# A change to a kernel

A Trainium2 kernel in raw Bass. Each change is traced through the code before it is run; then its result is given, and at the end why.

## The inputs

From the reference program:

~~~python
D_MODEL = 1024
BATCH = 1
SEQ = 256
DEPTH = 4
N_MIXERS = 3
N_A = (DEPTH + 2) // 3
N_B = (DEPTH + 1) // 3
N_C = DEPTH // 3
EPS = 1e-6
GM_CHUNK = 128
GM_GROUPS = 8
GM_INNER = 2 * D_MODEL
GM_GROUP_DIM = GM_INNER // GM_GROUPS
MLA_HEADS = 8
MLA_Q_RANK = D_MODEL // 4
MLA_KV_RANK = D_MODEL // 8
MLA_NOPE = 128
MLA_ROPE = 64
MLA_V = 128
ROPE_THETA = 10000.0
ATTN_BLOCK = 128
HG_HEADS = 8
HG_DK = 128
HG_DV = D_MODEL // HG_HEADS
HG_CHUNK = 64
FF_DIM = 2816
CONV_W = 3
DEPTH_2 = 2
D_MIX = D_MODEL
GROUP_DIM = 64
W_A = D_MIX // 4
W_SSD = D_MIX // 2
W_CONF = D_MIX - W_A - W_SSD
A_CONV = 3
SSD_HEAD_DIM = 64
SSD_HEADS = W_SSD // SSD_HEAD_DIM
SSD_GROUPS = 2
SSD_STATE = 128
SSD_CONV = 4
SSD_CHUNK = 128
SSD_XBC = W_SSD + 2 * SSD_GROUPS * SSD_STATE
CONF_KERNEL = 31
IN_COLS = 3 * W_A + W_SSD + SSD_XBC + SSD_HEADS + 2 * W_CONF
D_FF = ((8 * D_MODEL // 3 + 127) // 128) * 128
N_EXPERTS = 8
TOP_K = 2
D_FF_EXPERT = 7 * D_MODEL // 2
MOE_BLOCK = 128
EPS_2 = 1e-5
def setup_inputs(seed=0):
    out = dict(first_inputs(seed))
    for name, value in second_inputs(seed + 1).items():
        if name != "x":
            out[name + "_2"] = value
    return out
def setup_inputs(seed=0):
    import zlib
    import numpy as np
    out = dict(_drawn_inputs(seed))
    spreads = {}
    factors = {'conf_ln_g_2': 3.507,
     'conf_ln_b_2': 4.223,
     'norm_final_2': 8.125,
     'mla_q_norm_g': 3.006,
     'ssd_norm_w_2': 3.172,
     'norm_ffn_2': 2.934}
    for name, (base, spread) in spreads.items():
        noise = np.random.default_rng([zlib.crc32(name.encode()), seed]).standard_normal(out[name].shape)
        drawn = base * np.exp(spread * noise) if base else spread * noise
        out[name] = __import__('jax').numpy.asarray(drawn.astype(out[name].dtype))
    for name, factor in factors.items():
        out[name] = (out[name] * factor).astype(out[name].dtype)
    return out
~~~

## The kernel

This version passes the check below. Parts that the changes do not touch are left out, as marked.

~~~python
from contextlib import ExitStack
import concourse.bass as bass
from concourse import mybir
import numpy as np
F32 = mybir.dt.float32
I32 = mybir.dt.int32
ALU = mybir.AluOpType
ACT = mybir.ActivationFunctionType
AX_X = mybir.AxisListType.X
P = 128
TOK = 256
D = 1024
KD = D // P
DEPTH, DEPTH_2 = 4, 2
EPS, EPS_2 = 1e-6, 1e-5
FF = 2816
KF = FF // P
GM_INNER, GM_GROUPS = 2048, 8
KG = GM_INNER // P
HEADS = 8
Q_RANK, KV_RANK, NOPE, ROPE = 256, 128, 128, 64
ATT_SCALE = float((NOPE + ROPE) ** -0.5)
ROPE_THETA = 10000.0
W_A, W_SSD, W_CONF = 256, 512, 256
SSD_HEADS, SSD_GROUPS = 8, 2
CONF_KERNEL = 31
EXPERTS, EF = 8, 3584
KE = EF // P
SLOTS = P
PASSES = EXPERTS + (2 * TOK) // (SLOTS + 1)
LEVELS = [128, 64, 32, 16, 8, 4, 2, 1]
NEG = -1e30
RING = 4
SLAB_TILES = 16
ADA_SLABS = DEPTH * 6 * D // 256
ADA_ACT = 6
SLABS = {
# ... lines 38 to 64 left out
STAGES = [("ada", 0), ("gmlp", 0), ("ffn", 0), ("mla", 1), ("ffn", 1), ("hgrn", 2), ("ffn", 2),
# ... lines 66 to 81 left out
COL, NCOL = column_layout()
CONST = {"mask": 0, "ident": 8 * P, "tri": 9 * P, "neg": 10 * P, "ones": 11 * P, "sel": 13 * P,
         "iota": 21 * P, "prior": 22 * P, "expert": 22 * P + 8}
NCONST = 22 * P + 16
class Count:
    def __init__(self, sem):
        self.sem = sem
        self.seen = {}
        self.made = 0
    def tick(self):
        self.made += 1
        return self.sem
    def own(self, eng):
        eng.wait_ge(self.sem, self.made)
    def wait(self, eng, n=1):
        self.seen[eng] = self.seen.get(eng, 0) + n
        eng.wait_ge(self.sem, self.seen[eng])
    def now(self, eng):
        return self.seen.get(eng, 0)
    def skip(self, eng, n):
        self.seen[eng] = self.seen.get(eng, 0) + n
def build(nc, ins, out, stages=STAGES):
# ... lines 104 to 108 left out
    with ExitStack() as ctx:
        def sb(name, shape, dt=F32):
            return ctx.enter_context(nc.sbuf_tensor(name, shape, dt))
        def sem(name):
            return ctx.enter_context(nc.semaphore(name))
        ring = sb("ring", [P, RING, SLAB_TILES * P])
        X = sb("X", [P, KD, TOK])
        H = sb("H", [P, KD, TOK])
        T = sb("T", [P, KD, TOK])
        C = sb("C", [P, 4, 2, TOK])
        A = sb("A", [P, 32, TOK])
        B = sb("B", [P, 64, TOK])
        R = sb("R", [P, 2, TOK])
        MU = sb("MU", [P, TOK])
# ... lines 123 to 137 left out
        ps = [ctx.enter_context(nc.psum_tensor(f"ps{i}", [P, 512], F32)) for i in range(8)]
# ... lines 139 to 143 left out
        def V(name, i=0, n=1):
            return vec[:, COL[name] + i:COL[name] + i + n]
        def sel(h):
            return con[:, CONST["sel"] + h * P:CONST["sel"] + (h + 1) * P]
# ... lines 148 to 154 left out
        free_act = sem("free_act")
# ... lines 156 to 158 left out
        act_done = Count(sem("act_done"))
        act_pe = Count(sem("act_pe"))
        dve_act = Count(sem("dve_act"))
# ... lines 162 to 176 left out
        CREDIT = 4
        freed = {"act": CREDIT, "dve": CREDIT}
        def norm_of(kind, i):
            if kind == "final_1":
                return 0, None, X, COL["final_g"], None, None
            if kind == "final_2":
                return 1, None, H, COL["norm_final_2"], None, None
            if kind in ("hybrid", "swiglu", "moe"):
                return 1, None, H, COL["norm_mix_2" if kind == "hybrid" else "norm_ffn_2"] + i * KD, None, None
            m = i * 48 + (24 if kind == "ffn" else 0)
            return 0, m, H, COL["ffn_g" if kind == "ffn" else "mix_g"] + i * KD, m + KD, m + 2 * KD
        def run(do):
            for kind, i in stages:
                if kind != "ada":
                    do["norm"](norm_of(kind, i))
                if not kind.startswith("final"):
                    do[kind](i)
# ... lines 194 to 198 left out
        SPP = nu + nd
        EV_PE, EV_ACT, EV_ADD = 6, 4, 4
        h_total = KD * sum(norm_of(kind, i)[2] is H for kind, i in stages if kind != "ada")
        block = ctx.enter_context(nc.Block())
        def bank_uses(name):
            n = SLABS[name][0]
            who = {"gm_in": "act", "mla_a": "act", "mla_qb": "act", "mla_kvb": "act", "hg_in": "act",
                   "hy_in": "act"}.get(name, "dve")
            banks = {"ada": 0, "gm_out": 4, "ff_down": 4, "sw_down": 4, "moe_down": 4, "mla_qb": 12,
                     "mla_kvb": 8}.get(name, n)
            return banks, who
        before, total = {}, dict(freed)
# ... lines 211 to 272 left out
        def _(pe):
            mm = nc.tensor.matmul
            def slab_wait(g, r=0):
                pe.wait_ge(w_ready[g % RING], r * 16 + 16 * (g // RING + 1))
            def banks_back(sec):
                pe.wait_ge(free_act, before[sec]["act"])
                pe.wait_ge(free_dve, before[sec]["dve"])
            def bank_wait(sec, m, r=0):
                _, who = bank_uses(sec[0])
                pe.wait_ge({"act": free_act, "dve": free_dve}[who], r + (before[sec][who] + m - 3))
            def pair(bank, slot, src, n=TOK):
                for j in range(2):
                    for k in range(KD):
                        last = mm(bank[:, j * n:(j + 1) * n], ring[:, slot, k * 256 + j * P:k * 256 + j * P + P],
                                  src[:, k, :], start=(k == 0), stop=(k == KD - 1))
                return last
# ... lines 289 to 305 left out
            def deep_body(sec, src, i, kt, per_tile, r0):
# ... lines 307 to 309 left out
                for m in range(2):
                    pe.wait_ge(free_dve, i * 2 + r0[0] + (before[sec]["dve"] + m - 1))
                    for j in range(2):
                        for part in range(per_tile):
# ... lines 314 to 322 left out
            def gemm_deep(sec, src, kt, per_tile):
                banks_back(sec)
                with pe.Fori(0, 2) as i:
                    deep_body(sec, src, i, kt, per_tile, (0, 0))
            def stat(dst, tiles):
                for k, t in enumerate(tiles):
                    last = mm(dst, ones, t, start=(k == 0), stop=(k == len(tiles) - 1))
                return last
            def norm(_):
                for k in range(KD):
                    if k % 2 == 0:
                        dve_pe.wait(pe)
                    last = mm(ps[4][:, 0:TOK], ones, T[:, k, :], start=(k == 0), stop=(k == KD - 1))
                last.then_inc(pe_done.sem, 1)
            def ada(_):
                with pe.Fori(0, ADA_SLABS // 4) as i:
                    for b in range(4):
                        pe.wait_ge(ada_sum, i * 4 + (b + 1))
                        for j in range(2):
                            last = mm(ps[4][:, bass.ds(i * 8 + (2 * b + j), 1)], C[:, b, 0, j * P:(j + 1) * P],
                                      ones[:, 0:1], start=True, stop=True)
                        last.then_inc(slab_done, 1)
                pe.wait_ge(in_ready, 48)
            def gmlp(i):
                j = i // 3
                h_ready.wait(pe, KD)
                gemm(("gm_in", j), H)
                pe.wait_ge(free_act, before[("gm_out", j)]["act"])
                stat(ps[4][:, 0:TOK], [A[:, KG + k, :] for k in range(KG)]).then_inc(pe_done.sem, 1)
                dve_pe.wait(pe)
                stat(ps[4][:, 256:512], [B[:, k, :] for k in range(KG)]).then_inc(pe_done.sem, 1)
                for q in range(KG // 2):
                    act_pe.wait(pe)
                    if q >= 2:
                        act_pe.wait(pe)
                    for k in range(2):
                        for c in range(2):
                            last = nc.tensor.transpose(ps[4 + q % 2][:, (2 * k + c) * P:(2 * k + c + 1) * P],
                                                       A[:, KG + 2 * q + k, c * P:(c + 1) * P], ident)
                    last.then_inc(pe_done.sem, 1)
                act_pe.wait(pe, 2)
                for q in range(KG // 2):
                    if q >= 2:
# ... lines 366 to 374 left out
            def ffn(i):
                h_ready.wait(pe, KD)
                gemm(("ff_up", i), H)
                g_ready.wait(pe, KF)
                gemm_deep(("ff_down", i), A, KF, 2)
            def swiglu(_):
                h_ready.wait(pe, KD)
                gemm(("sw_up", 0), H)
                pe.wait_ge(free_dve, before[("sw_down", 0)]["dve"])
                gemm_deep(("sw_down", 0), A, KF, 2)
            def mla(i):
# ... lines 386 to 408 left out
                for b in range(4):
                    bank_wait(sec, b)
                    for j in range(2):
                        o = (2 * b + j) * P
                        last = mm(ps[b][:, j * TOK:(j + 1) * TOK], ring[:, g % RING, o:o + P], A[:, 2, :],
                                  start=True, stop=True)
                    last.then_inc(pe_done.sem, 1)
                for b in range(4):
                    bank_wait(sec, 4 + b)
                    t, half = b // 2, b % 2
                    last = mm(ps[b][:, :], A[:, 2, t * P:(t + 1) * P],
                              ring[:, g % RING, 1024 + half * 512:1024 + half * 512 + 512], start=True, stop=True)
                    last.then_inc(slab_done if b == 3 else pe_done.sem, 1)
                pe.wait_ge(free_act, before[("mla_o", 0)]["act"])
                dve_pe.wait(pe)
                def scores(h):
                    for q, (lo, hi) in enumerate([(0, P), (P, 384)]):
                        n = hi - lo
                        mm(ps[h % 2][:, lo:hi], B[:, 8 + h, q * P:(q + 1) * P], A[:, 8 + h, 0:n],
                           start=True, stop=False)
                        last = mm(ps[h % 2][:, lo:hi], B[:, 16 + h, q * P:(q + 1) * P], A[:, 3, 0:n],
                                  start=False, stop=True)
                    last.then_inc(pe_done.sem, 1)
                scores(0)
                for h in range(HEADS):
# ... lines 434 to 440 left out
                    last.then_inc(pe_done.sem, 1)
                    act_pe.wait(pe, 2 if h else 1)
                    pt = T[:, 4 + 2 * (h % 2):6 + 2 * (h % 2), :].rearrange("p a t -> p (a t)")
                    v = B[:, 32:40, :].rearrange("p (t a) c -> p t (a c)", t=2)
                    mm(ps[4 + h % 2][:, 0:TOK], v[:, 0, h * P:(h + 1) * P], pt[:, 0:256], start=True, stop=False)
                    mm(ps[4 + h % 2][:, P:TOK], v[:, 1, h * P:(h + 1) * P], pt[:, 256:384], start=False, stop=True)\
                        .then_inc(pe_done.sem, 1)
                act_pe.wait(pe)
                gemm(("mla_o", 0), B[:, 40:48, :])
            def hgrn(i):
# ... lines 451 to 463 left out
                for n, L in enumerate(LEVELS + [0]):
# ... lines 465 to 468 left out
                    for h in range(HEADS):
                        q, k = (B[:, 32 + h, :], B[:, 40 + h, :]) if L else (A[:, h, :], B[:, h, :])
                        if L == 128:
                            last = mm(ps[4 + h // 4][:, (h % 4) * P:(h % 4 + 1) * P], k[:, 0:P], q[:, P:TOK],
                                      start=True, stop=True)
                        else:
                            for t in range(2):
                                o = (h % 2) * TOK + t * P
                                last = mm(ps[4 + h // 2][:, o:o + P], k[:, t * P:(t + 1) * P],
                                          q[:, t * P:(t + 1) * P], start=True, stop=True)
                    last.then_inc(pe_done.sem, 1)
                dve_pe.wait(pe, 2)
                pe.wait_ge(free_act, before[("hg_in", 0)]["act"] + 16)
                iv = A[:, 24:32, :].rearrange("p (t a) c -> p t (a c)", t=2)
                att = B[:, 48:60, :].rearrange("p a c -> p (a c)").rearrange("p (h c) -> p h c", h=HEADS)
                for h in range(HEADS):
                    o = (h % 2) * TOK
                    mm(ps[h // 2][:, o:o + TOK], iv[:, 0, h * P:(h + 1) * P], att[:, h, 0:TOK],
                       start=True, stop=False)
                    last = mm(ps[h // 2][:, o + P:o + TOK], iv[:, 1, h * P:(h + 1) * P], att[:, h, TOK:384],
                              start=False, stop=True)
                    if h % 2:
                        last.then_inc(pe_done.sem, 1)
                dve_pe.wait(pe)
                for b in range(4):
                    last = mm(ps[4 + b][:, :], ones, B[:, 8 + 2 * b:10 + 2 * b, :], start=True, stop=True)
                last.then_inc(pe_done.sem, 1)
                dve_pe.wait(pe)
                gemm(("hg_o", 0), B[:, 32:40, :])
            def hybrid(i):
                h_ready.wait(pe, KD)
                gemm(("hy_in", i), H)
                dve_pe.wait(pe)
                for n in range(4):
                    last = nc.tensor.transpose(ps[4][:, n * P:(n + 1) * P],
                                               B[:, 20 + n // 2, (n % 2) * P:(n % 2 + 1) * P], ident)
                last.then_inc(pe_done.sem, 1)
                act_pe.wait(pe)
                for t in range(2):
                    for n in range(4):
                        last = nc.tensor.transpose(ps[5 + t][:, n * P:(n + 1) * P],
                                                   B[:, 12 + n, t * P:(t + 1) * P], ident)
                last.then_inc(pe_done.sem, 1)
                pe.wait_ge(free_act, before[("hy_out", i)]["act"])
                for g in range(SSD_GROUPS):
                    dst = ps[2 + g]
                    mm(dst[:, 0:TOK], B[:, 16 + g, 0:P], B[:, 18 + g, 0:TOK], start=True, stop=True)
                    last = mm(dst[:, TOK:384], B[:, 16 + g, P:TOK], B[:, 18 + g, P:TOK], start=True, stop=True)
                last.then_inc(pe_done.sem, 1)
                def spread(h):
                    mm(ps[h % 2][:, 0:TOK], sel(h), B[:, 21, :], start=True, stop=True).then_inc(pe_done.sem, 1)
                spread(0)
                dve_pe.wait(pe)
                for h in range(SSD_HEADS):
                    if h + 1 < SSD_HEADS:
                        spread(h + 1)
                    dve_pe.wait(pe)
                    m = T[:, 4 + 2 * (h % 2):6 + 2 * (h % 2), :].rearrange("p a t -> p (a t)")
                    xd = B[:, 24 + h, :]
                    y = ps[4 + h // 2]
                    mm(y[:, 0:TOK], xd[:, 0:P], m[:, 0:TOK], start=(h % 2 == 0), stop=False)
                    last = mm(y[:, P:TOK], xd[:, P:TOK], m[:, TOK:384], start=False, stop=(h % 2 == 1))
                    if h % 2:
                        last.then_inc(pe_done.sem, 1)
                dve_pe.wait(pe)
                for g in range(SSD_GROUPS):
                    last = stat(ps[0][:, g * TOK:(g + 1) * TOK], [B[:, 48 + 2 * g + k, :] for k in range(2)])
                last.then_inc(pe_done.sem, 1)
                dve_pe.wait(pe)
                stat(ps[1][:, 0:TOK], [A[:, 2 + k, :] for k in range(2)]).then_inc(pe_done.sem, 1)
                dve_pe.wait(pe)
                stat(ps[1][:, TOK:512], [A[:, 4 + k, :] for k in range(2)]).then_inc(pe_done.sem, 1)
                act_pe.wait(pe)
                dve_pe.wait(pe)
                gemm(("hy_out", i), B[:, 56:64, :])
            def moe(_):
# ... lines 545 to 557 left out
                chosen = [passes[:, 0, t, 0:EXPERTS] for t in range(2)]
                mm(ps[6][:, 0:8], tri, chosen[0], start=True, stop=True)
                mm(ps[6][:, 8:16], ones, chosen[0], start=True, stop=False)
                mm(ps[6][:, 8:16], tri, chosen[1], start=False, stop=True)
                mm(ps[6][:, 16:24], ones, chosen[0], start=True, stop=False)
                mm(ps[6][:, 16:24], ones, chosen[1], start=False, stop=True).then_inc(pe_done.sem, 1)
                act_pe.wait(pe)
                pe.wait_ge(dve_moe, 1)
                def gather():
                    for k in range(KD):
                        for t in range(2):
                            last = mm(ps[6 + k // 4][:, (k % 4) * SLOTS:(k % 4 + 1) * SLOTS],
                                      h_tok[:, t, k * P:(k + 1) * P], place[:, t * SLOTS:(t + 1) * SLOTS],
                                      start=(t == 0), stop=(t == 1))
                    last.then_inc(pe_moe, 1)
                gather()
                up, down = ("moe_up", 0), ("moe_down", 0)
                gu, gd, f0 = first_slab[up], first_slab[down], before[up]["dve"]
                pe.wait_ge(plan_ready, 1)
                count = pe.value_load(plan_i[0:1, PASSES:PASSES + 1], min_val=EXPERTS, max_val=PASSES)
                with pe.Fori(0, count) as p:
# ... lines 579 to 606 left out
                    for m in range(4):
                        if m >= 2:
                            pe.wait_ge(dve_add, p * EV_ADD + m)
                        for j in range(2):
                            o = (2 * m + j) * P
                            last = mm(ps[6 + m % 2][:, j * TOK:(j + 1) * TOK], y_slot[:, o:o + P], gplace_t,
                                      start=True, stop=True)
                        last.then_inc(pe_moe, 1)
            pe.wait_ge(con_ready, 16)
# ... lines 616 to 618 left out
        def _(act):
            af = nc.scalar.activation
            def step(ins):
                ins.then_inc(act_step.tick(), 1)
                act_step.own(act)
            def evac(sec, func, dst, count=None, m0=0):
                g0 = first_slab[sec] + m0
                count = count or SLABS[sec[0]][0]
                rounds = count // 4
                s = 0
                if rounds > 1:
                    with act.Fori(0, rounds) as i:
                        for b in range(4):
                            act.wait_ge(slab_done, i * 4 + (g0 + b + 1))
                            af(dst(i * 4 + b), ps[b][:, :], func).then_inc(free_act, 1)
                    s = rounds * 4
                for t in range(s, count):
                    act.wait_ge(slab_done, g0 + t + 1)
                    af(dst(t), ps[t % 4][:, :], func).then_inc(free_act, 1)
            def root(dst, src, n, e=0):
                return af(dst, src, ACT.Sqrt, bias=eps[:, e:e + 1], scale=1.0 / n)
            def tiles(buf, m0=0):
                return lambda m: buf[:, bass.ds(m * 2 + m0, 2), :].rearrange("p a t -> p (a t)")
            def norm(arg):
                e, shift = arg[0], arg[1]
                pe_done.wait(act)
                root(R[:, 0, :], ps[4][:, 0:TOK], D, e).then_inc(act_done.tick(), 1)
                if shift is not None:
                    for k in range(KD):
                        dve_act.wait(act)
                        af(H[:, k, :], T[:, k, :], ACT.Identity, bias=mod[:, shift + k:shift + k + 1])\
                            .then_inc(h_ready.sem, 1)
            def ada(_):
                af(cact[:, :], V("c", 0, KD), ACT.Silu).then_inc(act_done.tick(), 1)
                act_done.own(act)
                with act.Fori(0, ADA_SLABS // 4) as i:
                    for b in range(4):
                        act.wait_ge(w_ready[b], i * 16 + 16)
                        for k in range(ADA_ACT):
                            w = ring[:, b, k * 256:(k + 1) * 256]
                            ins = af(w, w, ACT.Copy, scale=cact[:, k:k + 1])
                        ins.then_inc(ada_scaled, 1)
                act.wait_ge(con_ready, 16)
                act.wait_ge(in_ready, 48)
            def gmlp(i):
# ... lines 664 to 667 left out
                root(R[:, 0, :], ps[4][:, 256:512], GM_INNER).then_inc(act_done.tick(), 1)
                dve_act.wait(act)
                for k in range(KG):
                    ins = af(A[:, KG + k, :], A[:, KG + k, :], ACT.Identity,
                             bias=V("gm_ln_b", j * KG + k), scale=V("gm_ln_g", j * KG + k))
                    if k % 2:
                        ins.then_inc(act_pe.tick(), 1)
                        q = k // 2
                        if q >= 1:
# ... lines 677 to 679 left out
            def copy_vt(q):
                pe_done.wait(act)
                af(B[:, 16 + 2 * q:18 + 2 * q, :].rearrange("p a t -> p (a t)"), ps[4 + q % 2][:, :],
                   ACT.Copy).then_inc(act_pe.tick(), 1)
            def ffn(i):
                sec = ("ff_up", i)
                g0 = first_slab[sec]
                f0 = before[sec]["dve"]
                def one(m, b, i4):
                    act.wait_ge(slab_done, i4 + (g0 + b + 1))
                    act.wait_ge(free_dve, i4 + (f0 + b))
                    for half in range(2):
                        c = m * 8 + (COL["ff_conv"] + i * KF * 8 + half * 4)
                        ins = af(C[:, b % 4, half, :], ps[b % 4][:, half * TOK:(half + 1) * TOK], ACT.Identity,
                                 bias=vec[:, bass.ds(c + 3, 1)], scale=vec[:, bass.ds(c + 2, 1)])
                    ins.then_inc(act_conv, 1)
                    act.wait_ge(free_dve, i4 + (f0 + b + 1))
                    af(C[:, b % 4, 0, :], C[:, b % 4, 0, :], ACT.Silu).then_inc(silu_done.sem, 1)
                with act.Fori(0, KF // 4) as r:
                    for b in range(4):
# ... lines 700 to 702 left out
            def swiglu(_):
                g0 = first_slab[("sw_up", 0)]
                with act.Fori(0, KF // 4) as i:
                    for b in range(4):
                        act.wait_ge(slab_done, i * 4 + (g0 + b + 1))
                        af(C[:, b, 0, :], ps[b][:, 0:TOK], ACT.Silu).then_inc(silu_done.sem, 1)
                for m in range(KF // 4 * 4, KF):
                    act.wait_ge(slab_done, g0 + m + 1)
                    af(C[:, m % 4, 0, :], ps[m % 4][:, 0:TOK], ACT.Silu).then_inc(silu_done.sem, 1)
            def mla(_):
                dve_act.wait(act)
                af(B[:, 60, :], B[:, 60, :], ACT.Sin)
                af(B[:, 61, :], B[:, 61, :], ACT.Sin).then_inc(act_done.tick(), 1)
# ... lines 716 to 720 left out
                for m in range(12):
# ... lines 722 to 725 left out
                    af(B[:, 8 + 2 * m:10 + 2 * m, :].rearrange("p a t -> p (a t)"), ps[m % 4][:, :], ACT.Copy)\
                        .then_inc(free_act, 1)
                g = first_slab[("mla_kvb", 0)]
                for b in range(4):
                    pe_done.wait(act)
                    af(A[:, 8 + 2 * b:10 + 2 * b, :].rearrange("p a t -> p (a t)"), ps[b][:, :], ACT.Copy)\
                        .then_inc(free_act, 1)
                for b in range(4):
                    if b == 3:
# ... lines 735 to 737 left out
                    af(B[:, 32 + 2 * b:34 + 2 * b, :].rearrange("p a t -> p (a t)"), ps[b][:, :], ACT.Copy)\
                        .then_inc(free_act, 1)
                for h in range(HEADS):
                    s = T[:, 2 * (h % 2):2 * (h % 2) + 2, :].rearrange("p a t -> p (a t)")
                    dve_act.wait(act)
                    o = 8 * (h % 2)
                    af(s[:, 0:P], s[:, 0:P], ACT.Exp, bias=small[:, o + 2:o + 3], accum_out=small[:, o + 4:o + 5])
                    af(s[:, P:384], s[:, P:384], ACT.Exp, bias=small[:, o + 3:o + 4],
                       accum_out=small[:, o + 5:o + 6]).then_inc(act_done.tick(), 1)
                    if h + 1 < HEADS:
                        pe_done.skip(act, 1)
                    if h == 0:
                        pe_done.skip(act, 1)
                    pe_done.wait(act)
                    af(T[:, 4 + 2 * (h % 2):6 + 2 * (h % 2), :].rearrange("p a t -> p (a t)")[:, 0:384],
                       ps[2 + h % 2][:, 0:384], ACT.Copy).then_inc(act_pe.tick(), 1)
                    pe_done.wait(act)
                    af(B[:, 40 + h, :], ps[4 + h % 2][:, 0:TOK], ACT.Copy).then_inc(act_pe.tick(), 1)
            def hgrn(_):
                dve_act.wait(act)
                af(lbs[:, 0:4, :], lbs[:, 0:4, :], ACT.Exp).then_inc(act_done.tick(), 1)
                evac(("hg_in", 0), ACT.Copy, tiles(A), count=12)
                act.wait_ge(free_act, before[("hg_in", 0)]["act"] + 12)
                af(A[:, 8:16, :], A[:, 8:16, :], ACT.Sigmoid).then_inc(act_done.tick(), 1)
                g0 = first_slab[("hg_in", 0)] + 12
                iv = A[:, 24:32, :].rearrange("p (t a) c -> p t (a c)", t=2)
                for b in range(4):
                    act.wait_ge(slab_done, g0 + b + 1)
                    af(iv[:, :, b * TOK:(b + 1) * TOK], ps[b][:, :].rearrange("p (t c) -> p t c", t=2), ACT.Copy)\
                        .then_inc(free_act, 1)
                dve_act.wait(act)
                af(B[:, 8:16, :], B[:, 8:16, :], ACT.Ln).then_inc(act_done.tick(), 1)
                for _ in LEVELS:
                    dve_act.wait(act)
                    step(af(B[:, 24:32, :], B[:, 24:32, :], ACT.Abs))
                    af(B[:, 24:32, :], B[:, 24:32, :], ACT.Exp, scale=-1.0).then_inc(act_done.tick(), 1)
                pe_done.skip(act, len(LEVELS) + 1)
                for b in range(4):
                    pe_done.wait(act)
                    af(B[:, 2 * b:2 * b + 2, :].rearrange("p a t -> p (a t)"), ps[b][:, :], ACT.Copy)\
                        .then_inc(free_act, 1)
                af(B[:, 24:32, :], A[:, 16:24, :], ACT.Silu)
                pe_done.wait(act)
                for b in range(4):
                    ins = root(B[:, 16 + 2 * b:18 + 2 * b, :].rearrange("p a t -> p (a t)"), ps[4 + b][:, :], P)
                ins.then_inc(act_done.tick(), 1)
            def hybrid(i):
                evac(("hy_in", i), ACT.Copy, tiles(A))
                dve_act.wait(act)
                step(af(B[:, 20, :], B[:, 20, :], ACT.Exp))
                af(B[:, 20, :], B[:, 20, :], ACT.Ln, bias=ones[:, 0:1])
                af(small[:, 0:1], V("a_log", i), ACT.Exp).then_inc(act_done.tick(), 1)
                pe_done.wait(act)
                af(B[:, 22:24, :].rearrange("p a t -> p (a t)"), ps[4][:, :], ACT.Copy).then_inc(act_done.tick(), 1)
                dve_act.wait(act)
                af(B[:, 12:20, :], B[:, 4:12, :], ACT.Silu).then_inc(act_pe.tick(), 1)
                af(B[:, 40:44, :], A[:, 6:10, :], ACT.Silu)
                af(A[:, 20:22, :], A[:, 20:22, :], ACT.Sigmoid).then_inc(act_done.tick(), 1)
                pe_done.skip(act, 2)
                for h in range(SSD_HEADS):
                    dve_act.wait(act)
                    m = T[:, 4 + 2 * (h % 2):6 + 2 * (h % 2), :].rearrange("p a t -> p (a t)")[:, 0:384]
                    af(m, m, ACT.Exp).then_inc(act_done.tick(), 1)
                pe_done.skip(act, SSD_HEADS + SSD_HEADS // 2)
                pe_done.wait(act)
                root(B[:, 52:54, :].rearrange("p a t -> p (a t)"), ps[0][:, :], 256, 1).then_inc(act_done.tick(), 1)
                pe_done.skip(act, 1)
                pe_done.wait(act)
                root(R[:, 0, :], ps[1][:, TOK:512], W_CONF, 1).then_inc(act_done.tick(), 1)
                dve_act.wait(act)
                for k in range(2):
                    ins = af(B[:, 62 + k, :], A[:, 2 + k, :], ACT.Silu, bias=V("conf_ln_b", i * 2 + k),
                             scale=V("conf_ln_g", i * 2 + k))
                ins.then_inc(act_pe.tick(), 1)
            def moe(_):
                pe_done.skip(act, 1)
                dve_act.wait(act)
                af(small[:, 40:42], small[:, 38:40], ACT.Exp).then_inc(act_done.tick(), 1)
                pe_done.wait(act)
                for n in range(4):
                    ins = af(B[:, 8 + 2 * n:10 + 2 * n, :].rearrange("p a t -> p (a t)"), ps[n][:, :], ACT.Copy)
                ins.then_inc(act_pe.tick(), 1)
                def copy_gathered():
                    for n in range(2):
                        ins = af(B[:, 16 + 2 * n:18 + 2 * n, :].rearrange("p a t -> p (a t)"), ps[6 + n][:, :],
                                 ACT.Copy)
                    ins.then_inc(act_moe, 1)
                pe_done.skip(act, 1)
                act.wait_ge(pe_moe, 1)
                copy_gathered()
                g0 = first_slab[("moe_up", 0)]
                act.wait_ge(plan_ready, 1)
                count = act.value_load(plan_i[0:1, PASSES:PASSES + 1], min_val=EXPERTS, max_val=PASSES)
                with act.Fori(0, count) as p:
                    with act.Fori(0, nu // 4) as i:
                        for b in range(4):
                            act.wait_ge(slab_done, p * SPP + i * 4 + (g0 + b + 1))
                            af(C[:, b, 0, 0:SLOTS], ps[b][:, 0:SLOTS], ACT.Silu).then_inc(silu_done.sem, 1)
                    act.wait_ge(pe_moe, p * EV_PE + 2)
                    copy_gathered()
                    act.wait_ge(pe_moe, p * EV_PE + 3)
                    af(gplace_t, ps[5][:, 256:512], ACT.Copy).then_inc(act_moe, 1)
                    for n in range(2):
# ... lines 841 to 847 left out
        def _(dve):
            tt, ts, stt = nc.vector.tensor_tensor, nc.vector.tensor_scalar, nc.vector.scalar_tensor_tensor
            def step(ins):
                ins.then_inc(dve_step.tick(), 1)
                dve_step.own(dve)
            def wide(ap, n):
                return ap.rearrange("p (o t) -> p o t", o=1).to_broadcast([P, n, TOK])
            def residual(sec, per_bank, gated):
                g0 = first_slab[sec]
                for m in range(4):
# ... lines 858 to 867 left out
                    ins.then_inc(free_dve, 1)
                    dve.wait_ge(free_dve, before[sec]["dve"] + m + 1)
                    square(m)
                squared[0] = True
            squared = [False]
            def square(m):
                xs = X[:, 2 * m:2 * m + 2, :]
                tt(T[:, 2 * m:2 * m + 2, :], xs, xs, ALU.mult).then_inc(dve_pe.tick(), 1)
            def norm(arg):
                _, shift, dst, gain, scale, gate = arg
                pe_done.skip(dve, 1)
                if not squared[0]:
                    for m in range(KD // 2):
                        square(m)
                squared[0] = False
                if shift is not None:
                    stt(out=acol[:, :], in0=mod[:, scale:scale + KD], scalar=1.0, in1=vec[:, gain:gain + KD],
# ... lines 885 to 888 left out
                for k in range(KD):
# ... lines 890 to 893 left out
                    if shift is not None:
                        ins.then_inc(dve_act.tick(), 1)
                    elif dst is X:
                        if k == KD - 1:
# ... lines 898 to 916 left out
            def gmlp(i):
# ... lines 918 to 927 left out
                step(nc.vector.reciprocal(R[:, 0, :], R[:, 0, :]))
                tt(v, v, wide(R[:, 0, :], KG), ALU.mult).then_inc(dve_act.tick(), 1)
                pe_done.skip(dve, KG // 2)
                for q in range(KG // 2):
# ... lines 932 to 937 left out
                    tt(u, u, t, ALU.mult).then_inc(dve_pe.tick(), 1)
                residual(("gm_out", j), 2, True)
            def ffn(i):
                sec = ("ff_up", i)
                def one(m, b, i4):
                    dve.wait_ge(act_conv, i4 + (i * KF + b + 1))
                    for d in (1, 2):
                        for half in range(2):
                            c = m * 8 + (COL["ff_conv"] + i * KF * 8 + half * 4)
                            o = C[:, b % 4, half, d:TOK]
                            ins = stt(out=o, in0=ps[b % 4][:, half * TOK:(half + 1) * TOK - d],
# ... lines 949 to 952 left out
                    ins.then_inc(free_dve, 1)
                    dve.wait_ge(free_dve, i4 + (before[sec]["dve"] + b + 1))
                    dve.wait_ge(silu_done.sem, i4 + (silu_done.now(dve) + b + 1))
                    tt(A[:, bass.ds(m * 1, 1), :], C[:, b % 4, 0:1, :], C[:, b % 4, 1:2, :], ALU.mult)\
# ... lines 957 to 962 left out
                silu_done.skip(dve, KF)
                residual(("ff_down", i), 4, True)
            def swiglu(_):
                s0 = silu_done.now(dve)
                with dve.Fori(0, KF // 4) as i:
                    for b in range(4):
                        dve.wait_ge(silu_done.sem, i * 4 + (s0 + b + 1))
                        tt(A[:, bass.ds(i * 4 + b, 1), :].rearrange("p a t -> p (a t)"), C[:, b, 0, :],
                           ps[b][:, TOK:512], ALU.mult).then_inc(free_dve, 1)
                for m in range(KF // 4 * 4, KF):
                    dve.wait_ge(silu_done.sem, s0 + m + 1)
                    tt(A[:, m, :], C[:, m % 4, 0, :], ps[m % 4][:, TOK:512], ALU.mult).then_inc(free_dve, 1)
                silu_done.skip(dve, KF)
                residual(("sw_down", 0), 4, False)
            def mla(_):
                ang, k, s, c = B[:, 62, :], B[:, 63, :], B[:, 60, :], B[:, 61, :]
# ... lines 979 to 987 left out
                ts(c, k, float(np.pi / 2), None, ALU.add)
                ts(s, ang, V("rope_sign"), None, ALU.mult).then_inc(dve_act.tick(), 1)
                act_done.wait(dve)
                dve.wait_ge(free_act, before[("mla_a", 0)]["act"] + 3)
                tt(B[:, 0:3, :], A[:, 0:3, :], A[:, 0:3, :], ALU.mult).then_inc(dve_pe.tick(), 1)
                tt(B[:, 3, :], A[:, 3, :], c, ALU.mult)
# ... lines 994 to 1001 left out
                ins.then_inc(dve_pe.tick(), 1)
                dve.wait_ge(free_act, before[("mla_qb", 0)]["act"] + 12)
                tt(B[:, 16:24, :], B[:, 16:24, :], wide(c, 8), ALU.mult)
                step(tt(B[:, 24:32, :], B[:, 24:32, :], wide(s, 8), ALU.mult))
                tt(B[:, 16:24, :], B[:, 16:24, :], B[:, 24:32, :], ALU.add).then_inc(dve_pe.tick(), 1)
                pe_done.skip(dve, 1 + 9 + 7)
                for h in range(HEADS):
# ... lines 1009 to 1018 left out
                    step(nc.vector.tensor_reduce(small[:, o + 1:o + 2], s_[:, P:384], AX_X, ALU.max))
                    ts(small[:, o + 2:o + 4], small[:, o:o + 2], -1.0, None, ALU.mult).then_inc(dve_act.tick(), 1)
                    act_done.wait(dve)
                    step(nc.vector.reciprocal(small[:, o + 6:o + 8], small[:, o + 4:o + 6]))
# ... lines 1023 to 1026 left out
                    pe_done.skip(dve, 2)
                residual(("mla_o", 0), 1, True)
            def hgrn(_):
                lb = lbs[:, 0:4, :]
                src = vec[:, COL["hg_lb"]:COL["hg_lb"] + DEPTH * KD].rearrange("p (d k) -> p d k", d=DEPTH)
                step(tt(lbs[:, 4:6, :], src[:, 0:2, :], src[:, 2:4, :], ALU.max))
                step(tt(lbs[:, 4, :], lbs[:, 4, :], lbs[:, 5, :], ALU.max))
                tt(lb, src, lbs[:, 4:5, :].to_broadcast([P, 4, KD]), ALU.subtract).then_inc(dve_act.tick(), 1)
                act_done.wait(dve)
                step(tt(lbs[:, 4:6, :], lbs[:, 0:2, :], lbs[:, 2:4, :], ALU.add))
# ... lines 1037 to 1045 left out
                step(ins)
                ts(B[:, 0:8, :], B[:, 8:16, :], -1.0, 1.0, ALU.mult, ALU.add).then_inc(dve_act.tick(), 1)
                act_done.wait(dve)
                for k in range(KD):
# ... lines 1050 to 1073 left out
                    else:
                        ins = tt(att[:, :, 0:3:2, :], att[:, :, 0:3:2, :], t4, ALU.add)
                        if n == len(LEVELS):
                            ins.then_inc(dve_pe.tick(), 1)
                        else:
                            step(ins)
                for n, L in enumerate(LEVELS):
                    g = 8 * TOK // (2 * L)
                    bv = bc.rearrange("p (g l) -> p g l", l=2 * L)
                    if n:
                        dve_pe.own(dve)
                    tt(dd.rearrange("p (g l) -> p g l", l=2 * L), bv,
                       bv[:, :, L - 1:L].to_broadcast([P, g, 2 * L]), ALU.subtract).then_inc(dve_act.tick(), 1)
                    if n:
                        gather(n - 1)
                    act_done.wait(dve)
                    tt(B[:, 32:40, :], A[:, 0:8, :], B[:, 24:32, :], ALU.mult)
                    tt(B[:, 40:48, :], B[:, 0:8, :], B[:, 24:32, :], ALU.mult).then_inc(dve_pe.tick(), 1)
                gather(len(LEVELS) - 1)
                gather(len(LEVELS))
                dve.wait_ge(free_act, before[("hg_in", 0)]["act"] + 20)
                tt(B[:, 8:16, :], B[:, 0:8, :], B[:, 0:8, :], ALU.mult).then_inc(dve_pe.tick(), 1)
                pe_done.skip(dve, 5)
                act_done.wait(dve)
                step(nc.vector.reciprocal(B[:, 16:24, :], B[:, 16:24, :]))
                step(stt(out=B[:, 0:8, :], in0=B[:, 0:8, :], scalar=V("hg_norm"), in1=B[:, 16:24, :],
                         op0=ALU.mult, op1=ALU.mult))
                tt(B[:, 32:40, :], B[:, 0:8, :], B[:, 24:32, :], ALU.mult).then_inc(dve_pe.tick(), 1)
                residual(("hg_o", 0), 1, True)
            def causal_conv(dst, src, n, col, taps, bias):
                for k in range(n):
                    w = col(k)
                    if bias:
                        ins = ts(dst(k), src(k), vec[:, w + taps - 1:w + taps], vec[:, w + taps:w + taps + 1],
                                 ALU.mult, ALU.add)
                    else:
                        ins = ts(dst(k), src(k), vec[:, w + taps - 1:w + taps], None, ALU.mult)
                for d in range(1, taps):
                    step(ins)
                    for k in range(n):
                        c = col(k) + taps - 1 - d
                        ins = stt(out=dst(k)[:, d:TOK], in0=src(k)[:, 0:TOK - d], scalar=vec[:, c:c + 1],
                                  in1=dst(k)[:, d:TOK], op0=ALU.mult, op1=ALU.add)
                return ins
            def hybrid(i):
                dve.wait_ge(free_act, before[("hy_in", i)]["act"] + SLABS["hy_in"][0])
                step(ts(B[:, 22, :], A[:, 22, :], V("dt_bias", i), None, ALU.add))
                step(ts(B[:, 21, :], B[:, 22, :], -1.0, None, ALU.mult))
                tt(B[:, 20, :], B[:, 21, :], B[:, 22, :], ALU.min).then_inc(dve_act.tick(), 1)
                step(ts(B[:, 22, :], B[:, 22, :], 0.0, None, ALU.max))
                nc.vector.memset(B[:, 24:32, :], 0.0)
                act_done.wait(dve)
                step(tt(B[:, 20, :], B[:, 20, :], B[:, 22, :], ALU.add))
                step(ts(B[:, 23, :], B[:, 20, :], small[:, 0:1], -1.0, ALU.mult, ALU.mult))
                nc.vector.tensor_tensor_scan(B[:, 21, :], ones_wide, B[:, 23, :], 0.0, ALU.mult, ALU.add)\
                    .then_inc(dve_pe.tick(), 1)
                causal_conv(lambda k: B[:, 4 + k, :], lambda k: A[:, 10 + k, :], 8,
                            lambda k: COL["conv_ssd"] + (i * 8 + k) * 5, 4, True).then_inc(dve_act.tick(), 1)
                step(tt(B[:, 0:2, :], A[:, 2:4, :], A[:, 4:6, :], ALU.mult))
                step(causal_conv(lambda k: B[:, 2 + k, :], lambda k: B[:, k, :], 2,
                                 lambda k: COL["conv_a"] + (i * 2 + k) * 3, 3, False))
                tt(B[:, 56:58, :], A[:, 0:2, :], B[:, 2:4, :], ALU.mult)
                act_done.wait(dve)
                act_done.wait(dve)
                pe_done.wait(dve, 2)
                cols = B[:, 22:24, :].rearrange("p a (r c) -> p (a r) c", c=P)
                for h in range(SSD_HEADS):
                    for t in range(2):
                        o = t * P + (h % 2) * 64
                        ins = ts(B[:, 24 + h, o:o + 64], ps[5 + t][:, h * 64:(h + 1) * 64],
                                 cols[:, t, h:h + 1], None, ALU.mult)
                ins.then_inc(dve_pe.tick(), 1)
                pe_done.wait(dve)
                cb = B[:, 32:35, :].rearrange("p a c -> p (a c)").rearrange("p (g c) -> p g c", g=2)
                for g in range(SSD_GROUPS):
                    tt(cb[:, g, 0:P], ps[2 + g][:, 0:P], tri, ALU.mult)
                    nc.vector.tensor_copy(cb[:, g, P:TOK], ps[2 + g][:, P:TOK])
                    ins = tt(cb[:, g, TOK:384], ps[2 + g][:, TOK:384], tri, ALU.mult)
                step(ins)
                for h in range(SSD_HEADS):
                    pe_done.wait(dve, 2 if h >= 3 and h % 2 else 1)
                    m = T[:, 4 + 2 * (h % 2):6 + 2 * (h % 2), :].rearrange("p a t -> p (a t)")[:, 0:384]
                    ts(m[:, 0:TOK], ps[h % 2][:, 0:TOK], cols[:, 2, h:h + 1], 0.0, ALU.subtract, ALU.min)
                    ts(m[:, TOK:384], ps[h % 2][:, P:TOK], cols[:, 3, h:h + 1], 0.0, ALU.subtract, ALU.min)\
                        .then_inc(dve_act.tick(), 1)
                    act_done.wait(dve)
                    tt(m, m, cb[:, h // 4, :], ALU.mult).then_inc(dve_pe.tick(), 1)
                pe_done.wait(dve)
                for p in range(4):
                    ins = stt(out=B[:, 36 + p, :], in0=B[:, 12 + p, :], scalar=V("d_skip", i * 4 + p),
                              in1=ps[4 + p][:, 0:TOK], op0=ALU.mult, op1=ALU.add)
                step(ins)
                step(tt(B[:, 44:48, :], B[:, 36:40, :], B[:, 40:44, :], ALU.mult))
                tt(B[:, 48:52, :], B[:, 44:48, :], B[:, 44:48, :], ALU.mult).then_inc(dve_pe.tick(), 1)
                step(tt(A[:, 18:20, :], A[:, 18:20, :], A[:, 20:22, :], ALU.mult))
                causal_conv(lambda k: A[:, 2 + k, :], lambda k: A[:, 18 + k, :], 2,
                            lambda k: COL["conf_conv"] + (i * 2 + k) * 32, CONF_KERNEL, True)\
                    .then_inc(dve_pe.tick(), 1)
                pe_done.wait(dve, 2)
                step(ts(MU[:, :], ps[1][:, 0:TOK], 1.0 / W_CONF, None, ALU.mult))
                step(tt(A[:, 2:4, :], A[:, 2:4, :], wide(MU[:, :], 2), ALU.subtract))
                tt(A[:, 4:6, :], A[:, 2:4, :], A[:, 2:4, :], ALU.mult).then_inc(dve_pe.tick(), 1)
                act_done.wait(dve)
                step(nc.vector.reciprocal(B[:, 52:54, :], B[:, 52:54, :]))
                for p in range(4):
                    ins = stt(out=B[:, 58 + p, :], in0=B[:, 44 + p, :], scalar=V("ssd_norm", i * 4 + p),
                              in1=B[:, 52 + p // 2, :], op0=ALU.mult, op1=ALU.mult)
                ins.then_inc(dve_pe.tick(), 1)
                pe_done.skip(dve, 1)
                act_done.wait(dve)
                step(nc.vector.reciprocal(R[:, 0, :], R[:, 0, :]))
                tt(A[:, 2:4, :], A[:, 2:4, :], wide(R[:, 0, :], 2), ALU.mult).then_inc(dve_act.tick(), 1)
                residual(("hy_out", i), 1, False)
            def moe(_):
                lg, eq, one, two, l2, gt = [rt[:, n, :, :] for n in range(6)]
# ... lines 1189 to 1191 left out
                def each(col):
                    return col.rearrange("p (t o) -> p t o", o=1).to_broadcast([P, 2, EXPERTS])
                def best(hot, logits, top):
                    step(nc.vector.tensor_reduce(top, logits, AX_X, ALU.max))
                    step(tt(eq, logits, each(top), ALU.is_equal))
                    step(tt(eq, eq, prior, ALU.mult))
                    step(nc.vector.tensor_reduce(pick, eq, AX_X, ALU.max))
                    step(tt(hot, eq, each(pick), ALU.is_equal))
# ... lines 1200 to 1206 left out
                tt(chosen, one, two, ALU.add).then_inc(dve_pe.tick(), 1)
                tt(small[:, 38:40], m2, m1, ALU.subtract).then_inc(dve_act.tick(), 1)
                act_done.wait(dve)
                step(ts(small[:, 42:44], small[:, 40:42], 1.0, None, ALU.add))
# ... lines 1211 to 1236 left out
                def put(dst, what, at):
                    for t in range(2):
                        ins = ts(dst[:, t * SLOTS:(t + 1) * SLOTS], iota, passes[:, 1, t, at],
                                 passes[:, what, t, at], ALU.is_equal, ALU.mult)
                    return ins
                put(place, 0, slice(0, 1)).then_inc(dve_moe, 1)
                f0, s0 = before[("moe_up", 0)]["dve"], silu_done.now(dve)
                dve.wait_ge(plan_ready, 1)
                count = dve.value_load(plan_i[0:1, PASSES:PASSES + 1], min_val=EXPERTS, max_val=PASSES)
# ... lines 1246 to 1263 left out
            for b in range(CREDIT):
                nc.vector.memset(small[:, 48 + b:49 + b], 0.0).then_inc(free_act, 1)
                nc.vector.memset(small[:, 56 + b:57 + b], 0.0).then_inc(free_dve, 1)
            dve.wait_ge(vec_ready, 16)
            run({"norm": norm, "ada": ada, "gmlp": gmlp, "ffn": ffn, "mla": mla, "hgrn": hgrn,
                 "hybrid": hybrid, "swiglu": swiglu, "moe": moe})
def columns(v):
    v = np.ascontiguousarray(v).reshape(-1, P)
    return v.T
def pairs(w):
    n = w.shape[1] // 256
    return w.reshape(KD, P, n, 256).transpose(2, 1, 0, 3).reshape(n, P, KD * 256)
def gate_and_value(w):
    k, n = w.shape
    return w.reshape(k, 2, n // 256, P).transpose(0, 2, 1, 3).reshape(k, n)
def deep(w, tiles):
    parts = w.shape[0] // P // tiles
    return w.reshape(parts, tiles, P, 8, P).transpose(3, 0, 2, 1, 4).reshape(8 * parts, P, tiles * P)
def lay_out(v):
    f = {k: np.asarray(a) for k, a in v.items()}
    def zeros(*shape):
        return np.zeros(shape, np.float32)
# ... lines 1286 to 1317 left out
    def taps(w, b, tiles):
        rows = [w] if b is None else [w, b[None]]
        w = np.concatenate(rows)
        return w.reshape(w.shape[0], tiles, P).transpose(2, 1, 0).reshape(P, -1)
    def padded(x):
        return np.concatenate([x, zeros(P - SSD_HEADS)]).reshape(P, 1)
# ... lines 1324 to 1327 left out
    vectors = {
# ... lines 1329 to 1332 left out
        "final_g": columns(f["final_g"]), "norm_mix_2": columns(f["norm_mix_2"]),
        "conv_a": np.concatenate([taps(w, None, 2) for w in f["conv_a_w_2"]], 1),
        "conv_ssd": np.concatenate([taps(w, b, 8) for w, b in zip(f["conv_ssd_w_2"], f["conv_ssd_b_2"])], 1),
        "dt_bias": np.concatenate([padded(x) for x in f["dt_bias_2"]], 1),
        "a_log": np.concatenate([padded(x) for x in f["a_log_2"]], 1),
# ... lines 1338 to 1345 left out
    }
    assert [(n, COL[n]) for n in vectors] == list(COL.items())
    a["vectors"] = np.concatenate(list(vectors.values()), 1)
    s, t = np.arange(P)[:, None], np.arange(P)[None, :]
# ... lines 1350 to 1362 left out
def kernel(**inputs):
# ... lines 1364 to 1366 left out
    from concourse.bass_utils import run_bass_kernel_spmd as _run
    nc = _bacc.Bacc("TRN2", target_bir_lowering=False, num_devices=1)
    arrays = lay_out(inputs)
    ins = {k: nc.dram_tensor(k, x.shape, _mybir.dt.from_np(x.dtype), kind="ExternalInput").ap()
           for k, x in arrays.items()}
    out = nc.dram_tensor("out", (P, KD, TOK), _mybir.dt.float32, kind="ExternalOutput").ap()
# ... lines 1373 to 1377 left out
~~~

## The check

Each version is built for the chip and then run in the instruction-level simulator with its race detector on. The run must end, and the outputs must be finite and agree with the reference within bounds. A version can fail by a data race, a semaphore race, a deadlock, NaN or inf, wrong values, a read of memory that it has not written, or a refusal by the build. The simulator fills memory that was never written with NaN and refuses most reads of bytes that still belong to an earlier tile.

## Change 1, to the kernel above

~~~diff
--- before.py
+++ after.py
@@ -784,15 +784,15 @@
             def hybrid(i):
                 evac(("hy_in", i), ACT.Copy, tiles(A))
                 dve_act.wait(act)
+                af(B[:, 12:20, :], B[:, 4:12, :], ACT.Silu).then_inc(act_pe.tick(), 1)
+                af(B[:, 40:44, :], A[:, 6:10, :], ACT.Silu)
+                af(A[:, 20:22, :], A[:, 20:22, :], ACT.Sigmoid).then_inc(act_done.tick(), 1)
+                dve_act.wait(act)
                 step(af(B[:, 20, :], B[:, 20, :], ACT.Exp))
                 af(B[:, 20, :], B[:, 20, :], ACT.Ln, bias=ones[:, 0:1])
                 af(small[:, 0:1], V("a_log", i), ACT.Exp).then_inc(act_done.tick(), 1)
                 pe_done.wait(act)
                 af(B[:, 22:24, :].rearrange("p a t -> p (a t)"), ps[4][:, :], ACT.Copy).then_inc(act_done.tick(), 1)
-                dve_act.wait(act)
-                af(B[:, 12:20, :], B[:, 4:12, :], ACT.Silu).then_inc(act_pe.tick(), 1)
-                af(B[:, 40:44, :], A[:, 6:10, :], ACT.Silu)
-                af(A[:, 20:22, :], A[:, 20:22, :], ACT.Sigmoid).then_inc(act_done.tick(), 1)
                 pe_done.skip(act, 2)
                 for h in range(SSD_HEADS):
                     dve_act.wait(act)
@@ -1116,24 +1116,24 @@
                                   in1=dst(k)[:, d:TOK], op0=ALU.mult, op1=ALU.add)
                 return ins
             def hybrid(i):
+                dve.wait_ge(free_act, before[("hy_in", i)]["act"] + 9)
+                causal_conv(lambda k: B[:, 4 + k, :], lambda k: A[:, 10 + k, :], 8,
+                            lambda k: COL["conv_ssd"] + (i * 8 + k) * 5, 4, True).then_inc(dve_act.tick(), 1)
+                step(tt(B[:, 0:2, :], A[:, 2:4, :], A[:, 4:6, :], ALU.mult))
+                step(causal_conv(lambda k: B[:, 2 + k, :], lambda k: B[:, k, :], 2,
+                                 lambda k: COL["conv_a"] + (i * 2 + k) * 3, 3, False))
+                tt(B[:, 56:58, :], A[:, 0:2, :], B[:, 2:4, :], ALU.mult)
                 dve.wait_ge(free_act, before[("hy_in", i)]["act"] + SLABS["hy_in"][0])
                 step(ts(B[:, 22, :], A[:, 22, :], V("dt_bias", i), None, ALU.add))
                 step(ts(B[:, 21, :], B[:, 22, :], -1.0, None, ALU.mult))
                 tt(B[:, 20, :], B[:, 21, :], B[:, 22, :], ALU.min).then_inc(dve_act.tick(), 1)
                 step(ts(B[:, 22, :], B[:, 22, :], 0.0, None, ALU.max))
                 nc.vector.memset(B[:, 24:32, :], 0.0)
-                act_done.wait(dve)
+                act_done.wait(dve, 2)
                 step(tt(B[:, 20, :], B[:, 20, :], B[:, 22, :], ALU.add))
                 step(ts(B[:, 23, :], B[:, 20, :], small[:, 0:1], -1.0, ALU.mult, ALU.mult))
                 nc.vector.tensor_tensor_scan(B[:, 21, :], ones_wide, B[:, 23, :], 0.0, ALU.mult, ALU.add)\
                     .then_inc(dve_pe.tick(), 1)
-                causal_conv(lambda k: B[:, 4 + k, :], lambda k: A[:, 10 + k, :], 8,
-                            lambda k: COL["conv_ssd"] + (i * 8 + k) * 5, 4, True).then_inc(dve_act.tick(), 1)
-                step(tt(B[:, 0:2, :], A[:, 2:4, :], A[:, 4:6, :], ALU.mult))
-                step(causal_conv(lambda k: B[:, 2 + k, :], lambda k: B[:, k, :], 2,
-                                 lambda k: COL["conv_a"] + (i * 2 + k) * 3, 3, False))
-                tt(B[:, 56:58, :], A[:, 0:2, :], B[:, 2:4, :], ALU.mult)
-                act_done.wait(dve)
                 act_done.wait(dve)
                 pe_done.wait(dve, 2)
                 cols = B[:, 22:24, :].rearrange("p a (r c) -> p (a r) c", c=P)
~~~

### Trace

1. The diff, hunk by hunk.
 - ACT `hybrid`: the two Silu calls and the Sigmoid move up, directly behind the first `dve_act.wait(act)` after `evac`. Exp, Ln, `a_log` Exp and the `ps[4]` copy follow a second `dve_act.wait(act)`. Touches B[4:12], B[12:20], B[40:44], A[6:10], A[20:22], B[20], B[22:24], small, act_pe, act_done, dve_act.
 - DVE `hybrid`: both causal convs and the B[56:58] product move to the front, behind a new `wait_ge(free_act, before + 9)`. The full `SLABS["hy_in"][0]` wait now precedes the dt work. `act_done.wait(dve)` becomes `wait(dve, 2)`, and one later wait goes.

2. Is +9 enough for the moved DVE reads? `evac(("hy_in", i), ACT.Copy, tiles(A))` writes A[2m:2m+2] for tile m and increments `free_act` once. IN_COLS = 768 + 512 + 1024 + 8 + 512 = 2824; at 256 columns a slab that is 12 slabs, which fits the use of A[22]. `total` starts at the credit of 4, so `before + 9` means tiles 0 to 8, A[0:18]. The convs and products read A[10:18], A[2:6] and A[0:2]. All are covered.

3. Do the dve_act values pair up? DVE now ticks at the end of the SSD conv (n+1), then at the min into B[20] (n+2). ACT's first wait meets n+1 before `af(B[:, 12:20, :], B[:, 4:12, :], ACT.Silu)`; its second meets n+2 before the Exp of B[20]. Both pairs are right.

4. Does act_done pair up? ACT ticks at Sigmoid (a+1), `a_log` Exp (a+2) and the `ps[4]` copy (a+3). DVE's `wait(dve, 2)` covers Ln's B[20] and small[:, 0:1]. The next single wait covers B[22:24]. The total stays three, so later waits keep their numbers.

5. Can it hang? ACT needs the conv, which needs nine evacuations that precede it in ACT's program. PE first takes `dve_pe`, from the scan, then `act_pe`, already ticked. DVE reaches the scan after a+2, which ACT reaches after n+2; no cycle forms. ACT's `pe_done.wait` still meets the B[20:22] transpose, which follows the scan, so the copy over B[22:24] comes after DVE's reads there.

6. Which order did the moved ACT block lose? Before, its preceding waits led back to DVE's `free_act >= before + 12`, so every `evac` write had completed. Now only n+1 stands in front, and it leads back to `free_act >= before + 9`.
 - `af(B[:, 40:44, :], A[:, 6:10, :], ACT.Silu)` reads tiles 3 and 4. Both are inside the nine.
 - `af(A[:, 20:22, :], A[:, 20:22, :], ACT.Sigmoid)` reads and overwrites A[20:22]. Those bytes come from tile 10.

7. Is tile 10 complete before the Sigmoid by any other route? `evac` has rounds = 12 // 4 = 3. Trip i=0 takes tiles 0–3, i=1 tiles 4–7, and i=2 tiles 8–11; b=2 there writes A[20:22] and makes `free_act` before + 11. After it ACT issues tile 11, the n+1 wait, two Silus and the Sigmoid.
 - Tile 11's `slab_done` wait leads to PE's bank wait, `before + 11 - 3` = before + 8, which is short of 11.
 - The n+1 increment came after DVE saw before + 9 only; the before + 12 wait sits later in DVE's program.
 - Neither Silu is followed by an own wait; `act_pe` is ticked but ACT does not wait on it.
 Thus no wait carries tile 10's completion to the Sigmoid.

8. Does one engine's queue order close that? The Trainium skill, on the Vector engine, measures that consecutive dependent operations without a semaphore can read stale data, including a ScalarE accumulator output used as the next operation's `scale`. It calls ScalarE's queue strict FIFO, but does not state that an earlier write has landed when a later ACTIVATE reads. The kernel itself fences such pairs: `step(af(B[:, 20, :], ..., ACT.Exp))` before Ln, and in hgrn `act.wait_ge(free_act, before + 12)` before its own Sigmoid over evacuated tiles. The read-after-write and write-after-write on A[20:22] are unordered.

9. Remaining places. B[0:12] and B[56:58] are written earlier, while hy_in still streams; that gemm reads H, and the nine evacuations follow PE's and ACT's earlier program. The `small` and A[22] accesses stay behind their former waits. In-place conv steps keep their `step` fences. No operand changes form.

10. Weighing: counts, data ranges for DVE, and progress hold. The one fault is the Sigmoid on A[20:22] against evacuation tile 10, unordered in the wait graph on every schedule. In time, the values would likely be right; the forecast is a race report rather than wrong numbers. What remains open is only whether the detector grants same-engine order here; the fences in the code suggest it does not.

Verdict before the run: it fails with a data race (chance of passing: 14 in 100).

### Result

The version failed with a data race.

~~~text
RaceCondition: Single-core race (core 0)
READ(A) without proper synchronization with prior op WRITE(A) which is Activation instruction #1111, but this READ is only synchronized with Activation instructions through #1109.
Prior Instruction I-6358 : ACT Activation out=[dt.float32@A_set:R[Activation_tmp_6356][[8192, 128], [1, 512]]] in=[dt.float32@ps2_set:[[512, 128], [1, 512]], 0, 1, 0] func=ActivationFunctionType.Copy  update:S[free_act]++1
Current Instruction I-6378 : ACT Activation out=[dt.float32@A_set+5120:[[8192, 128], [1, 512]]] in=[dt.float32@A_set+5120:[[8192, 128], [1, 512]], 0, 1, 0] func=ActivationFunctionType.Sigmoid  update:S[act_done]++1
~~~

## Trying a fix

Steps 6 to 8 found this. I-6378 is the Sigmoid at A+5120 (A[20:22]); I-6358, Activation #1111, is evacuation tile 10. Coverage through #1109 is tile 8, the `+ 9` wait. ACT needs `free_act` at `before + 12` directly before the Sigmoid.

~~~diff
--- before.py
+++ after.py
@@ -787,4 +787,5 @@
                 af(B[:, 12:20, :], B[:, 4:12, :], ACT.Silu).then_inc(act_pe.tick(), 1)
                 af(B[:, 40:44, :], A[:, 6:10, :], ACT.Silu)
+                act.wait_ge(free_act, before[("hy_in", i)]["act"] + SLABS["hy_in"][0])
                 af(A[:, 20:22, :], A[:, 20:22, :], ACT.Sigmoid).then_inc(act_done.tick(), 1)
                 dve_act.wait(act)
~~~

The added wait holds the Sigmoid until all twelve evacuations have landed, as `hgrn` does before its own Sigmoid. All twelve increments precede it in ACT's program, so it cannot hang, and no tick count changes. The Silus read only tiles 3 and 4 or the finished conv. A remaining risk is a second race hidden in the reordered block, such as the two unanswered `dve_act` ticks, but both come from DVE in order. Chance of passing: 90 in 100.

The patched version passed the check.

The run confirms the cure by real ordering; the patched version was not run on a chip. "ACT needs `free_act` at `before + 12`" is more than tile 10 requires: `before + 11` names it, and 12 adds tile 11. "Two unanswered `dve_act` ticks" misleads, since each has its own `dve_act.wait(act)`. The wait gives up ACT's freedom to start the Sigmoid before tile 11 lands; the early DVE convs stay. The Sigmoid could also stand directly behind ACT's second `dve_act.wait(act)`, because DVE makes that tick after its wait for all twelve tiles; this placement was not run.

## Why change 1 failed

The rule is the kernel's own: an ACT instruction that works on evacuated tiles needs a wait which covers their completion, even where ACT wrote them. Before the change, the Sigmoid stood behind DVE ticks made after DVE had waited for all twelve tiles, so the order came through DVE.

Whether a chip would be harmed is unclear. The Trainium skill measures stale reads between adjacent unsynchronised operations, and on the Vector engine one intervening operation removed them. Here tile 11's copy and two Silus lie between.

The trace in hindsight. The forecast of a race report was right. Steps 6 and 7 decided it, and their bounds hold: before + 9 from the first tick, before + 8 from tile 11's `slab_done`, against before + 11 for tile 10. Steps 2 and 4 also hold: 2824 columns give 12 slabs, and the act_done total stays three. Step 10 left open "whether the detector grants same-engine order here"; the message answers that it does not, for two ACT instructions. Its remark that values "would likely be right" is a guess that no result tests. Step 5's finding of no cycle and step 9's view of the early B writes agree with the patched version, which keeps those moves and passes. The body of `gemm`, where `bank_wait` would be called, and part of `residual` are left out, so steps 7 and 9 rest partly on unseen lines.

To carry over. When a producer's wait is lowered to a partial count and a consumer on another engine moves behind its earlier tick, recheck every operand of that consumer against the lower count, including data its own engine wrote: this checker does not accept ACT program order as completion.
